# A change to a kernel

A Trainium2 kernel in Tile. Each change is traced through the code before it is run; then its result is given, and at the end why.

## The inputs

From the reference program:

~~~python
D_MODEL = 1024
BATCH = 1
SEQ = 512
DEPTH = 1
CHUNK = 64
PLE_DIM = 256
BRANCH_WIDTH = D_MODEL // 2
N_BRANCH = 4
SG_BLOCK = 128
SG_GROUPS = 4
SG_WIDTH = BRANCH_WIDTH
GLA_HEADS = 4
GLA_DK = 64
GLA_DV = BRANCH_WIDTH // GLA_HEADS
GLA_RANK = 16
GLA_TAU = 16.0
ATT_HEADS = 8
ATT_HD = BRANCH_WIDTH // ATT_HEADS
ATT_BAND = 9
MAX_REL = 256
REL_TABLE = CHUNK + MAX_REL
CONV_WIDTH = BRANCH_WIDTH
CONV_K = 31
D_FF = 4 * D_MODEL
EPS = 1e-6
NEG_INF = -1e30
IN_SPLITS = (SG_WIDTH, SG_WIDTH,
             GLA_HEADS * GLA_DK, GLA_HEADS * GLA_DK, GLA_HEADS * GLA_DV, GLA_HEADS * GLA_DV, GLA_RANK,
             ATT_HEADS * ATT_HD, ATT_HEADS * ATT_HD, ATT_HEADS * ATT_HD,
             CONV_WIDTH, CONV_WIDTH)
IN_COLS = 2 * SG_WIDTH + 2 * GLA_HEADS * GLA_DK + 2 * GLA_HEADS * GLA_DV + GLA_RANK + 3 * ATT_HEADS * ATT_HD + 2 * CONV_WIDTH
kernel_name = "hybrid_gated_branch_streaming_encoder"
_drawn_inputs = setup_inputs
def setup_inputs(seed: int = 0) -> dict:
    key = jax.random.key(seed)
    ks = iter(jax.random.split(key, 40))
    def nrm(shape, scale):
        return scale * jax.random.normal(next(ks), shape, jnp.float32)
    def gain(shape):
        return 1.0 + nrm(shape, 0.05)
    L = DEPTH
    return {
        "x": nrm((BATCH, SEQ, D_MODEL), 1.0),
        "p": nrm((DEPTH, BATCH, SEQ, PLE_DIM), 1.0),
        "norm1_g": gain((L, D_MODEL)),
        "w_in": nrm((L, D_MODEL, IN_COLS), D_MODEL ** -0.5),
        "sg_ln_g": gain((L, SG_WIDTH)),
        "sg_ln_b": nrm((L, SG_WIDTH), 0.02),
        "sg_w": nrm((L, SG_GROUPS, SG_BLOCK, SG_BLOCK), SG_BLOCK ** -0.5),
        "sg_b": 1.0 + nrm((L, SG_GROUPS, SG_BLOCK), 0.1),
        "gla_w_a2": nrm((L, GLA_RANK, GLA_HEADS * GLA_DK), GLA_RANK ** -0.5),
        "gla_b_a": nrm((L, GLA_HEADS * GLA_DK), 0.1),
        "gla_norm_g": gain((L, GLA_HEADS * GLA_DV)),
        "att_rel_bias": nrm((L, ATT_HEADS, REL_TABLE), 0.5),
        "conv_dw_w": nrm((L, CONV_K, CONV_WIDTH), CONV_K ** -0.5),
        "conv_dw_b": nrm((L, CONV_WIDTH), 0.02),
        "conv_ln_g": gain((L, CONV_WIDTH)),
        "conv_ln_b": nrm((L, CONV_WIDTH), 0.02),
        "w_branch": nrm((L, N_BRANCH, BRANCH_WIDTH, D_MODEL), BRANCH_WIDTH ** -0.5),
        "w_gate": nrm((L, N_BRANCH, D_MODEL, D_MODEL), D_MODEL ** -0.5),
        "b_gate": nrm((L, N_BRANCH, D_MODEL), 0.02),
        "w_out": nrm((L, D_MODEL, D_MODEL), D_MODEL ** -0.5),
        "norm2_g": gain((L, D_MODEL)),
        "w_ff1": nrm((L, D_MODEL, D_FF), D_MODEL ** -0.5),
        "w_ff2": nrm((L, D_FF, D_MODEL), D_FF ** -0.5),
        "norm3_g": gain((L, D_MODEL)),
        "w_ple_gate": nrm((L, D_MODEL, D_MODEL), D_MODEL ** -0.5),
        "b_ple_gate": nrm((L, D_MODEL), 0.02),
        "w_ple": nrm((L, PLE_DIM, D_MODEL), PLE_DIM ** -0.5),
        "final_g": gain((D_MODEL,)),
    }
def setup_inputs(seed=0):
    import zlib
    import numpy as np
    out = dict(_drawn_inputs(seed))
    spreads = {}
    factors = {'sg_ln_g': 4.318,
     'sg_ln_b': 21.851,
     'gla_b_a': 4.424,
     'gla_norm_g': 3.877,
     'conv_dw_b': 4.948,
     'conv_ln_g': 3.456,
     'conv_ln_b': 8.0,
     'b_gate': 8.0,
     'norm3_g': 36.272,
     'b_ple_gate': 200.0,
     'sg_b': 3.862,
     'att_rel_bias': 4.308}
    for name, (base, spread) in spreads.items():
        noise = np.random.default_rng([zlib.crc32(name.encode()), seed]).standard_normal(out[name].shape)
        drawn = base * np.exp(spread * noise) if base else spread * noise
        out[name] = __import__('jax').numpy.asarray(drawn.astype(out[name].dtype))
    for name, factor in factors.items():
        out[name] = (out[name] * factor).astype(out[name].dtype)
    return out
~~~

## The kernel

This version passes the check below. Parts that the changes do not touch are left out, as marked.

~~~python
from contextlib import ExitStack
import concourse.bass as bass
import concourse.tile as tile
from concourse import mybir
F32 = mybir.dt.float32
F32R = mybir.dt.float32r
I32 = mybir.dt.int32
AF = mybir.ActivationFunctionType
OP = mybir.AluOpType
PSUM = bass.MemoryType.PSUM
S = 512
D = 1024
BW = 512
EPS = 1e-6
NKD = D // 128
NKB = BW // 128
DFF = 4096
CONV_K = 31
SPLITS = (512, 512, 256, 256, 512, 512, 16, 512, 512, 512, 512, 512)
NAMES = ("sg_u", "sg_v", "g_q", "g_k", "g_v", "g_r", "g_a", "a_q", "a_k", "a_v", "c_a", "c_g")
COL = {}
_o = 0
for _n, _w in zip(NAMES, SPLITS):
    COL[_n] = _o
    _o += _w
VEC = {}
_o = 0
for _n, _w in (("n1", 8), ("n2", 8), ("n3", 8), ("dwb", 4), ("slg", 4), ("glag", 4), ("clg", 4), ("clb", 4),
               ("bg", 32), ("dww", 4 * CONV_K)):
    VEC[_n] = _o
    _o += _w
NVEC = _o
HALF0 = VEC["glag"]
W_SLOTS = 5
LEAD = 3
RAW = 4
FILL = 0.85
WARM = 4
E_SLOTS = 26
PAD = 16
SUMS = {"Q1": ("11",), "Q2": ("21",), "Q5": ("11", "12"), "Q6": ("11", "12", "22"), "Q7": ("12", "22"),
        "Q3": ("22",), "Q4": ("11", "12", "22", "21")}
ONTO = {"Q5": "Q1", "Q6": "Q5", "Q4": "Q6"}
ORDER = "Q1 F0 Q2 F1 Q5 F2 F3 Q6 F4 F5 Q7 F6 Q3 F7 Q4".split()
ORDER_LAST = "Q1 Q5 Q2 U0 Q6 Q3 Q7 U1 Q4".split()
MAKE = {"Q1": "s1", "Q2": "s2", "Q5": "s3", "F3": "s4", "Q6": "n22", "F5": "next a11", "Q4": "next a12"}
MAKE_LAST = {"Q1": "a12", "Q5": "s2", "Q2": "s4", "U0": "s3", "Q6": "n22"}
USES = {"Q1": "a11", "Q2": "a12", "Q5": "s1", "Q6": "s2", "Q7": "s3", "Q3": "s4", "Q4": "n22"}
GATES = ((1, 0), (1, 1), (0, 0), (0, 1), (3, 0), (3, 1))
GATE_SUMS = {"Q5": ("11", "12"), "Q1": ("11",), "Q6": ("11", "12", "22"), "Q2": ("21",), "Q7": ("12", "22"),
             "Q3": ("22",), "Q4": ("11", "12", "22", "21")}
GATE_ONTO = {"Q6": "Q5", "Q4": "Q6"}
GATE_ORDER = "Q5 Q1 B0 B1 Q6 Q2 Q3 Q7 B2 B3 Q4".split()
def gate_steps():
    out = []
    for i, e in enumerate(GATES + (None,)):
        for p in GATE_ORDER:
            if p in ("B0", "B1"):
                out.append((p, GATES[i - 1]) if i else ("S", 2 + int(p[1])))
            elif e is not None:
                out.append((p, e))
    return out
def layout():
    out = []
    loads = []
    at = {}
    def flush():
        for i in range(len(at.setdefault("done", [])), len(out)):
            at["done"].append(i)
            loads.append(((i,), out[i][-1], None))
    tok = lambda n: [("tok", "w_in", COL[n], 512, (2 * i, 2 * i + 1), 1024) for i in range(4)]
    ch = lambda n, m: ("ch", "w_in", COL[n] + 128 * m, 1024)
    out += tok("a_v")
    out += [("gka", i, 816 if i < 2 else 544) for i in range(3)]
    out += tok("g_v")
    for m in range(4):
        out += [ch("a_q", m), ch("a_k", m)]
    for m in range(4):
        out += [ch("c_g", m), ch("c_a", m)]
    out += [ch("g_q", m) for m in range(2)]
    out += [ch("g_r", m) for m in range(4)]
    def branch(n):
        for m in range(8):
            out.append(("gate", n, m, 1024))
            if m % 2 == 0:
                out.append(("br", n, m // 2, 1024))
    branch(2)
    out += tok("sg_v")
    out += [ch("sg_u", m) for m in range(2)]
    flush()
    last = {}
    blocks = {}
    for p, e in gate_steps():
        if p == "S":
            out.append(ch("sg_u", e))
            flush()
        elif p[0] == "B":
            if int(p[1]) % 2 == 0:
                out.append(("br", e[0], 2 * e[1] + int(p[1]) // 2, 1024))
                flush()
        else:
            if p == "Q5":
                for b in ("11", "12", "21", "22"):
                    blocks[b] = len(out)
                    out.append(("gblock", *e, int(b[0]) - 1, int(b[1]) - 1, 1024))
                    at["done"].append(blocks[b])
            old = GATE_ONTO.get(p)
            new = GATE_SUMS[p][len(GATE_SUMS[old]) if old else 0:]
            loads.append((tuple(blocks[b] for b in new), 1024, last[old] if old else None))
            last[p] = len(loads) - 1
    out += [("ch", "w_out", 128 * m, 1024) for m in range(8)]
    flush()
    ff1 = lambda g, m: ("ch", "w_ff1", 1024 * g + 128 * m, 1024)
    out += [ff1(0, m) for m in range(8)]
    flush()
    for g in range(4):
        blocks = {}
        for e in ("11", "12", "21", "22"):
            for h in range(2):
                blocks[e, h] = len(out)
                out.append(("ff2", g, int(e[0]) - 1, int(e[1]) - 1, h, 1024))
                at["done"].append(blocks[e, h])
        last = {}
        for e in ORDER if g < 3 else ORDER_LAST:
            if e[0] == "F":
                out.append(ff1(g + 1, int(e[1])))
                flush()
            elif e[0] == "U":
                out.append(("tok", "w_ple", 512 * int(e[1]), 512, (0, 1), 1024))
                flush()
            else:
                for h in range(2):
                    old = ONTO.get(e) if g < 3 or e != "Q5" else None
                    new = SUMS[e][len(SUMS[old]) if old else 0:]
                    loads.append((tuple(blocks[n, h] for n in new), 1024, last[old, h] if old else None))
                    last[e, h] = len(loads) - 1
    for half in range(2):
        out += [("tok", "w_ple_gate", 512 * half, 512, (2 * i, 2 * i + 1), 1024) for i in (2, 3, 0, 1)]
    flush()
    return out, loads
PIECES, LOADS = layout()
BY_DMA = {j for j, (srcs, n, onto) in enumerate(LOADS) if PIECES[srcs[0]][0] in ("gate", "br") and PIECES[srcs[0]][1] == 2
          or PIECES[srcs[0]][1:3] == ("w_in", COL["sg_v"])}
GROWN = {e[2] for e in LOADS if e[2] is not None}
def build(tc, x, w, vec, wa2, sgw, rows, rb, pt, out):
    nc = tc.nc
    PE, ACT, DVE, POOL = nc.tensor, nc.scalar, nc.vector, nc.gpsimd
    ctx = ExitStack()
    gpool = ctx.enter_context(tc.tile_pool(name="sb", bufs=1, reuse_waits="tile"))
    ppool = ctx.enter_context(tc.tile_pool(name="ps", bufs=1, space=PSUM))
    ctx.enter_context(tc.manual_schedule())
    early = ExitStack()
    epool = early.enter_context(tc.tile_pool(name="early", bufs=1, reuse_waits="tile"))
    attention = ExitStack()
    apool = attention.enter_context(tc.tile_pool(name="attention", bufs=1, reuse_waits="tile"))
    cnt = [0]
    cost = {"pe": 0.0, "dve": 0.0}
    def name(p):
        cnt[0] += 1
        return f"{p}{cnt[0]}"
    def U(dt=F32):
        return epool.tile([128, 512], dt, tag="u", bufs=E_SLOTS, name=name("u"))
    def X(dt=F32R):
        return gpool.tile([128, 512], dt, tag="x", bufs=16, name=name("x"))
    def H(dt=F32):
        return gpool.tile([128, 512], dt, tag="h", bufs=8, name=name("h"))
    def V():
        return gpool.tile([128, 512], F32, tag="v", bufs=3, name=name("v"))
    def bank():
        return ppool.tile([128, 512], F32, tag="bank", bufs=8, name=name("b"))
    def small(n):
        return gpool.tile([128, n], F32, tag=f"s{n}", bufs=8, name=name("s"))
    def size(ap):
        n = 1
        for d in ap.shape[1:]:
            n *= d
        return n
    def tt(o, a, b, op):
        cost["dve"] += 125 + 1.095 * size(o)
        return DVE.tensor_tensor(o, a, b, op=op)
    def stt(o, a, s, b, op0, op1):
        cost["dve"] += (125 if isinstance(s, float) else 190) + 1.095 * size(o)
        return DVE.scalar_tensor_tensor(o, a, s, b, op0=op0, op1=op1)
    def ts(o, a, s1, s2, op0, op1=None):
        cost["dve"] += 125 + 0.83 * size(o)
        if op1 is None:
            return DVE.tensor_scalar(o, a, s1, None, op0=op0)
        return DVE.tensor_scalar(o, a, s1, s2, op0=op0, op1=op1)
    def copy(o, a, **k):
        return ACT.activation(o, a, AF.Copy, **k)
    def mm(o, l, r, start, stop, **k):
        n = max(size(r), 256)
        cost["pe"] += n / 2.4 * (1 if r.dtype == F32R else 4) + 13
        PE.matmul(o, l, r, start=start, stop=stop, **k)
    def transpose(o, i):
        cost["pe"] += 110
        PE.transpose(o, i, ident)
    def split(src, slot=None):
        hi, lo = (slot or U)(F32R), (slot or U)(F32R)
        copy(hi, src)
        tt(lo, src, hi.bitcast(F32), OP.subtract)
        return hi, lo
    def splits(srcs):
        his, los = [X() for _ in srcs], [X() for _ in srcs]
        for hi, src in zip(his, srcs):
            copy(hi, src)
        for hi, lo, src in zip(his, los, srcs):
            tt(lo, src, hi.bitcast(F32), OP.subtract)
        return list(zip(his, los))
    def col(n, i):
        return vecs[:, VEC[n] + i:VEC[n] + i + 1]
    ident = gpool.tile([128, 128], F32, name="ident")
    later = gpool.tile([128, 128], F32, name="later")
    jp = gpool.tile([128, 128], I32, name="jp")
    mean = gpool.tile([128, 128], F32, name="mean")
    ind = gpool.tile([128, 2], F32, name="ind")
    ones = gpool.tile([128, 1], F32, name="ones")
    mhalf = gpool.tile([128, 16], F32, name="mhalf")
    vecs = gpool.tile([128, NVEC], F32, name="vecs")
    sq3 = gpool.tile([128, 2, 4], F32, name="sq3")
    gpool.tile([128, PAD], F32, name="pad")
    warm = U()
    raws, parts, grown = {}, {}, {}
    late = {}
    state = {"dma": 0, "split": 0}
    def load_piece():
        j = state["dma"]
        if j >= len(LOADS):
            return
        srcs, n, onto = LOADS[j]
        if onto is None:
            if j in GROWN:
                t = late["pool"].tile([128, 1024], F32, tag="grow", bufs=late["grow"], name=name("grow"))
            else:
                t = gpool.tile([128, 1024], F32, tag="raw", bufs=RAW, name=name("raw"))
            for a, b in ((0, 512), (512, n)) if j == 0 else ((0, n),):
                nc.sync.dma_start(t[:, a:b], w[srcs[0], :, a:b])
            srcs = srcs[1:]
        else:
# ... lines 240 to 246 left out
    def split_piece(between=None):
# ... lines 248 to 250 left out
        hi = gpool.tile([128, 1024], F32R, tag="wh", bufs=W_SLOTS, name=name("wh"))
        lo = gpool.tile([128, 1024], F32R, tag="wl", bufs=W_SLOTS, name=name("wl"))
# ... lines 253 to 261 left out
                tt(lo[:, a:b], t[:, a:b], hi[:, a:b].bitcast(F32), OP.subtract)
        parts[j] = (hi, lo)
        state["split"] += 1
        while state["dma"] < min(state["split"] + RAW, len(LOADS)) and (LOADS[state["dma"]][2] or 0) < state["split"]:
            load_piece()
    def prefetch(last, lead, most=2):
        k = 0
        while state["split"] < len(LOADS) and state["split"] <= last + lead:
            if state["split"] > last and k >= most:
                break
            split_piece()
            k += 1
    side = []
    filler = []
    def advance(point="start"):
        for e in list(side):
            if e[2] != point:
                continue
            if e[1] > 0:
                e[1] -= 1
                continue
            try:
                r = next(e[0])
                e[1:] = (0, r) if isinstance(r, str) else (r or 0, "start")
            except StopIteration:
                side.remove(e)
    def start(g, wait=0, first=False):
        side.insert(0 if first else len(side), [g, wait, "start"])
    def fill():
        while filler and cost["dve"] < FILL * cost["pe"]:
            try:
                next(filler[0])
            except StopIteration:
                filler.pop(0)
    now = [None]
    def middle():
        advance("mid")
        prefetch(*now[0])
    def step(last, mms, evac, own=True, lead=LEAD):
        prefetch(last, 0)
        now[0] = (last, lead)
        advance()
        b = bank() if own else None
        mms(b)
        fill()
        if evac is not None:
            evac(b)
        return b
    def tok_steps(key, pieces, xs, nw, after, counts=None, lead=LEAD):
        bs = [bank() for _ in range(4)]
        k0 = 0
        for i in range(pieces):
            n = counts[i] if counts else 2
            def mms(_, i=i, n=n, k0=k0):
                for k in range(n):
                    if k == n // 2:
                        middle()
                    for tb in range(4):
                        tok_mm(bs[tb][:, :nw], base[key] + i, k, tb, xs[k0 + k], nw, k0 + k == 0, k0 + k == NKD - 1)
            step(base[key] + i, mms, None, own=False, lead=lead)
            k0 += n
        for tb in range(4):
            after(tb, bs[tb])
    def ch_mm(b, j, xs, c0=0, width=128):
        hi, lo = parts[j]
        n = len(xs)
        sl = lambda t, k: t[:, k * width + c0:k * width + c0 + 128]
        seq = []
        for k in range(n - 1):
            seq += [(hi, k, 0), (hi, k, 1)]
        seq += [(lo, k, 0) for k in range(n - 1)]
        seq += [(hi, n - 1, 0), (hi, n - 1, 1), (lo, n - 1, 0)]
        for i, (t, k, q) in enumerate(seq):
            if i == len(seq) // 2:
                middle()
            mm(b, sl(t, k), xs[k][q], i == 0, i == len(seq) - 1)
    def tok_mm(o, j, i, tb, xk, nw, first, last, c0=0, cn=None):
        hi, lo = parts[j]
        c = slice(i * nw + c0, i * nw + c0 + (cn or nw))
        t = slice(tb * 128, tb * 128 + 128)
        mm(o, xk[0][:, t], hi[:, c], first, False)
        mm(o, xk[0][:, t], lo[:, c], False, False)
        mm(o, xk[1][:, t], hi[:, c], False, last)
    def power(ms, n):
        r = small(n)
        POOL.tensor_tensor(r, ms, mhalf[:, :n], op=OP.pow)
        return r
    def token_stats(b, ss, n=4, c0=0):
        for tb in range(4):
            mm(b[:, c0 + tb:c0 + tb + 1], ss[:, tb * 128:tb * 128 + 128], ones, True, True)
    def spread(r, c0=0):
        b = bank()
        for tb in range(4):
            transpose(b[:, tb * 128:tb * 128 + 128], r[:, c0 + tb:c0 + tb + 1].to_broadcast([128, 128]))
        return b
    def row(i):
        t = U()
        nc.sync.dma_start(t, bass.AP(tensor=rows.tensor, offset=rows.offset + i * 512, ap=[[0, 128], [1, 512]]))
        return t
    POOL.iota(jp, pattern=[[1, 128]], base=0, channel_multiplier=-1)
    DVE.memset(warm, 0.0)
    ACT.activation(ones, warm[:, 0:1], AF.Exp)
    DVE.memset(ones, 1.0)
    xs_raw = []
    def load_x():
        t = H()
        nc.sync.dma_start(t, x[len(xs_raw)])
        xs_raw.append(t)
    load_x()
    nc.sync.dma_start(vecs, vec)
    load_piece()
    load_x()
    load_x()
    load_piece()
    load_x()
    load_x()
    load_piece()
    load_x()
    load_x()
    load_x()
    load_piece()
    b = bank()
    for i in range(WARM):
        PE.matmul(b[:, 0:256], warm[:, 0:128], warm[:, 0:256], start=True, stop=True)
    DVE.tensor_scalar(ident, jp, 0.0, None, op0=OP.is_equal)
    DVE.memset(mhalf, -0.5)
    base = {}
    j = 0
    for key, n in (("a_v", 4), ("gka", 3), ("g_v", 4), ("qk", 8), ("conv", 8), ("g_q", 2), ("g_r", 4), ("br2", 12),
                   ("sg_v", 4), ("sg_u", 2)):
        base[key] = j
        j += n
    for p, e in gate_steps():
        if p not in ("B1", "B3"):
            base[p, e] = j
            j += 1
    for key, n in (("w_out", 8), ("ff", 8)):
        base[key] = j
        j += n
    for g in range(4):
        for e in ORDER if g < 3 else ORDER_LAST:
            base[e, g] = j
            j += 2 if e[0] == "Q" else 1
    for key in ("ple0", "ple1"):
        base[key] = j
        j += 4
    assert j == len(LOADS)
    ss = None
    xg = []
    vb = [bank() for _ in range(4)]
    xn = []
    st = {}
    for k in range(NKD):
        def scaled(k=k):
            hi, lo = U(F32R), U(F32R)
            copy(hi, xs_raw[k], scale=col("n1", k))
            stt(lo, xs_raw[k], col("n1", k), hi.bitcast(F32), OP.mult, OP.subtract)
            xg.append((hi, lo))
        if k == 0:
            scaled()
        if k % 2 == 0 or k > 4:
            split_piece(scaled if k > 4 else None)
        if k and k <= 4 or k > 4 and len(xg) == k:
            scaled()
        sq = U()
        ACT.activation(sq, xs_raw[k], AF.Square)
        if ss is None:
            ss = sq
        else:
            n_ = U()
            POOL.tensor_tensor(n_, ss, sq, op=OP.add)
            ss = n_
        if k == NKD - 1:
            b = bank()
            token_stats(b, ss)
            ms = small(4)
            ts(ms, b[:, 0:4], 1.0 / D, EPS, OP.mult, OP.add)
            r1 = power(ms, 4)
        for tb in range(4):
            tok_mm(vb[tb], k // 2, k % 2, tb, xg[k], 512, k == 0, k == NKD - 1)
        if k == NKD - 2:
            DVE.memset(ind, 0.0)
            DVE.memset(ind[0:64, 0:1], 1.0 / 16)
            DVE.memset(ind[64:128, 1:2], 1.0 / 16)
            DVE.memset(mean, 1.0 / BW)
            DVE.tensor_scalar(later, jp, 0.0, 1.0 / 16, op0=OP.is_lt, op1=OP.mult)
            DVE.memset(later[64:128, 0:64], 0.0)
            ts(vecs[:, HALF0:], vecs[:, HALF0:], 0.5, None, OP.mult)
    av = []
    for tb in range(4):
        av.append([])
        for i in range(2):
            t = U(F32R)
            v = t.rearrange("p (h q d) -> p h q d", h=4, q=2)
            src = vb[tb][:, i * 256:i * 256 + 256].rearrange("p (h d) -> p h d", h=4)
            copy(v[:, :, 0], src, scale=r1[:, tb:tb + 1])
            stt(v[:, :, 1], src, r1[:, tb:tb + 1], v[:, :, 0].bitcast(F32), OP.mult, OP.subtract)
            av[tb].append(t)
    def normalise():
        b = spread(r1)
        r1b = U()
        copy(r1b, b)
        yield
        for k in range(0, NKD, 2):
            ts_ = [U(), U()]
            for i in range(2):
                stt(ts_[i], xs_raw[k + i], col("n1", k + i), r1b, OP.mult, OP.mult)
            xn.extend(splits(ts_))
            yield
    wa2t = U()[0:33, 0:256]
    nc.sync.dma_start(wa2t, wa2)
    pads = []
    gk, gv, gq, gs, yb = [], [], [], [], [None] * 4
    alr = epool.tile([128, 64], F32, name="alr")
    def gla():
        b = bank()
        for tb in range(4):
            transpose(b[0:16, tb * 128:tb * 128 + 128], alr[:, tb * 16:tb * 16 + 16])
        at = U()
        POOL.memset(at[0:32], 0.0)
        copy(at[0:16], b[0:16])
        POOL.memset(at[32:33], 1.0)
        yield
        la = []
        for i in range(2):
            z = bank()
            for q in range(2):
                tb = 2 * i + q
                mm(z[:, q * 256:q * 256 + 256], at[0:33, tb * 128:tb * 128 + 128], wa2t, True, True)
            la.append(z)
        es = []
        for i in range(2):
            e = U()
            ACT.activation(e, la[i], AF.Abs)
            es.append(e)
        for e in es:
            ACT.activation(e, e, AF.Exp, scale=-1.0)
        for i in range(2):
            ACT.activation(es[i], es[i], AF.Ln, bias=1.0)
            stt(es[i], la[i], 0.0, es[i], OP.min, OP.subtract)
        la = es
        yield 1
        kd = []
        tot = bank()
        for i in range(2):
            b = bank()
            mm(b, later, la[i], True, True)
            e = U()
            ACT.activation(e, b, AF.Exp)
            tt(e, e, gk[i], OP.mult)
            kd.append(e)
        for tb in range(4):
            for pr in range(2):
                c = pr * 8 + tb * 2
                mm(tot[:, c:c + 2], la[tb // 2][:, (tb % 2) * 256 + pr * 128:(tb % 2) * 256 + pr * 128 + 128],
                   ind, True, True)
        dec = small(16)
        ACT.activation(dec, tot[:, 0:16], AF.Exp)
        yield 1
        while not pads:
            yield
        sts = []
        for c in range(8):
            tb, r0 = c // 2, 64 * (c % 2)
            b = bank()
            s = U()
            qq = [slice(pr * 256, pr * 256 + 256) for pr in range(2)]
            for pr, q in enumerate(qq):
                mm(b[:, q], kd[tb // 2][r0:r0 + 64, (tb % 2) * 256 + pr * 128:(tb % 2) * 256 + pr * 128 + 128],
                   gv[tb][r0:r0 + 64, q], True, True)
            for pr, q in enumerate(qq):
                if c:
                    stt(s[:, q], sts[-1][:, q], dec[:, pr * 8 + c:pr * 8 + c + 1], b[:, q], OP.mult, OP.add)
                else:
                    copy(s[:, q], b[:, q])
            sts.append(s)
            if c % 2:
                yield
        while len(gs) < 4:
            yield
        on = []
        for tb in range(4):
            o = [bank(), bank()]
            for c in (2 * tb, 2 * tb + 1):
                for h in range(4):
                    pr, r0 = h // 2, 64 * (h % 2)
                    mm(o[h % 2][64 * (c % 2):64 * (c % 2) + 64, pr * 128:pr * 128 + 128],
                       gq[pr][r0:r0 + 64, c * 64:c * 64 + 64],
                       sts[c][r0:r0 + 64, pr * 256 + (h % 2) * 128:pr * 256 + (h % 2) * 128 + 128], True, True)
            q, t = U(), U()
            ms = small(4)
            for i in range(2):
                ACT.activation(q[:, i * 256:i * 256 + 256], o[i][:, :256], AF.Square)
            cost["dve"] += 600
            DVE.tensor_reduce(ms, q.rearrange("p (h e) -> p h e", h=4), axis=mybir.AxisListType.X, op=OP.add)
            ts(ms, ms, 1.0 / 128, EPS, OP.mult, OP.add)
            r = power(ms, 4)
            for i in range(2):
                tt(t[:, i * 256:i * 256 + 256].rearrange("p (h e) -> p h e", h=2),
                   o[i][:, :256].rearrange("p (h e) -> p h e", h=2),
                   r[:, 2 * i:2 * i + 2, None].to_broadcast([128, 2, 128]), OP.mult)
            on.append(t)
            yield
        yield 1
        for h in range(4):
            b = bank()
            for tb in range(4):
                transpose(b[:, tb * 128:tb * 128 + 128], on[tb][:, ((h % 2) * 2 + h // 2) * 128:][:, :128])
            y = U()
            stt(y, b, col("glag", h), gs[h], OP.mult, OP.mult)
            yb[h] = split(y, H)
            if h % 2:
                yield
    start(normalise(), 0)
    def after(tb, b):
        if tb % 2 == 0:
            gk.append(H())
        copy(gk[-1][:, (tb % 2) * 256:(tb % 2) * 256 + 256], b[:, 0:256], scale=r1[:, tb:tb + 1])
        copy(alr[:, tb * 16:tb * 16 + 16], b[:, 256:272], scale=r1[:, tb:tb + 1])
    tok_steps("gka", 3, xg, 272, after, (3, 3, 2))
    start(gla(), 1, True)
    def after(tb, b):
        t = H()
        copy(t, b, scale=r1[:, tb:tb + 1])
        gv.append(t)
    tok_steps("g_v", 4, xg, 512, after)
    xg = xs_raw = None
    qs, ks_, ysum, yc = {}, {}, {}, [None] * 4
    order = (3, 2, 0, 1)
    at_q = {3: (0, 0), 2: (1, 0), 0: (1, 384), 1: (2, 0)}
    at_k = {0: (0, 0), 1: (1, 0), 3: (1, 384), 2: (2, 0)}
    def rel_load(h):
        m = V()
        nc.sync.dma_start(m, bass.AP(tensor=rb.tensor, offset=rb.offset + h * 639, ap=[[1, 128], [1, 512]]))
        rels[h] = m
    rels = {}
    for h in range(2):
        rel_load(h)
    def stacked(b, scale):
        t = apool.tile([128, 2, 512], F32R, tag="stack", bufs=6, name=name("stack"))
        for i in range(2):
            copy(t[0:64, i], b[64 * i:64 * i + 64], scale=scale)
        for i in range(2):
            stt(t[64:128, i], b[64 * i:64 * i + 64], scale, t[0:64, i].bitcast(F32), OP.mult, OP.subtract)
        return t
    def swapped(s):
        t = apool.tile([128, 2, 512], F32R, tag="stack", bufs=6, name=name("stack"))
        POOL.dma_start(t[0:64], s[64:128])
        POOL.dma_start(t[64:128], s[0:64])
        return t
    def head(h):
        hp, r0 = divmod(h, 2)
        r0 *= 64
        if h < 6:
            rel_load(h + 2)
        yield "mid"
        rel = rels.pop(h)
        POOL.memset(rel[0:64, 0:64], -1e30)
        q1, q2, k1 = (t[:, h % 2] for t in (*qs[hp], ks_[hp]))
        p = [U() for _ in range(3)]
        mx, nmx, sm, rc = small(4), small(4), small(4), small(4)
        sc = [bank() for _ in range(3)]
        def rows_of(t, b_):
            i, c = at_q[b_]
            return t[i][:, c:c + 128 * (b_ + 1)]
        for b_ in order:
            o = rows_of(sc, b_)
            n = 128 * (b_ + 1)
            tq = slice(b_ * 128, b_ * 128 + 128)
            mm(o, q1[:, tq], k1[:, 0:n], True, False)
            mm(o, q2[:, tq], k1[:, 0:n], False, True)
        for b_ in order:
            n = 128 * (b_ + 1)
            cost["dve"] += 80 + 1.05 * n
            DVE.tensor_tensor_reduce(out=rows_of(p, b_), in0=rows_of(sc, b_), in1=rel[:, 0:n][:, ::-1],
                                     scale=1.0, scalar=-3e38, op0=OP.add, op1=OP.max,
                                     accum_out=mx[:, b_:b_ + 1])
        ts(nmx, mx, -1.0, None, OP.mult)
        yield
        for b_ in order:
            pb = rows_of(p, b_)
            ACT.activation(pb, pb, AF.Exp, bias=nmx[:, b_:b_ + 1], accum_out=sm[:, b_:b_ + 1])
        yield "mid"
        DVE.reciprocal(rc, sm)
        for b_ in order:
            pb = rows_of(p, b_)
            ts(pb, pb, rc[:, b_:b_ + 1], None, OP.mult)
        yield
        tp = [bank() for _ in range(3)]
        for jb in (0, 1, 3, 2):
            i, c = at_k[jb]
            for b_ in range(jb, 4):
                transpose(tp[i][:, c + (b_ - jb) * 128:c + (b_ - jb) * 128 + 128],
                          rows_of(p, b_)[:, jb * 128:jb * 128 + 128])
        th, tl = [], []
        for i, n in ((0, 512), (1, 512), (2, 256)):
            hi, lo = U(F32R), U(F32R)
            copy(hi[:, :n], tp[i][:, :n])
            tt(lo[:, :n], tp[i][:, :n], hi[:, :n].bitcast(F32), OP.subtract)
            th.append(hi)
            tl.append(lo)
        yield
        o = bank()
        for jb in range(4):
            i, c = at_k[jb]
            n = 512 - 128 * jb
            v = av[jb][h // 4][:, (h % 4) * 128:(h % 4) * 128 + 128]
            dst = o[:, 128 * jb:512]
            mm(dst, v, th[i][:, c:c + n], jb == 0, False)
            mm(dst, v, tl[i][:, c:c + n], False, jb == 3)
# ... lines 672 to 681 left out
        def evac_q(b, hp=hp):
            t = stacked(b, 0.125)
            qs[hp] = (t, swapped(t))
        def evac_k(b, hp=hp):
            ks_[hp] = stacked(b, 1.0)
            start(head(2 * hp), 0)
            start(head(2 * hp + 1), 1)
# ... lines 689 to 691 left out
    def pair_split(pair, out):
        his, los = [U(F32R) for _ in pair], [U(F32R) for _ in pair]
        for hi, t in zip(his, pair):
            copy(hi, t)
        yield
        for hi, lo, t in zip(his, los, pair):
            tt(lo, t, hi.bitcast(F32), OP.subtract)
        out.extend(zip(his, los))
    acc = [None] * 4
    yd = []
    def taps():
        for t in range(CONV_K):
            for m in range(4):
                src = pads[m][:, t:t + 512]
                wc = vecs[:, VEC["dww"] + m * CONV_K + t:VEC["dww"] + m * CONV_K + t + 1]
                if t == 0:
                    acc[m] = U()
                    ts(acc[m], src, wc, col("dwb", m), OP.mult, OP.add)
                else:
                    stt(acc[m], src, wc, acc[m], OP.mult, OP.add)
                yield
        start(conv_norm(), 0)
# ... lines 714 to 758 left out
    for m in range(4):
        hold = {}
        def evac_g(b, hold=hold):
            t = U()
            ACT.activation(t, b, AF.Tanh, scale=0.5)
            hold["t"] = t
        def evac_a(b, hold=hold, m=m):
            t = epool.tile([128, 544], F32, name=f"pad{m}")
            DVE.memset(t[:, 0:CONV_K - 1], 0.0)
            stt(t[:, CONV_K - 1:CONV_K - 1 + 512], hold["t"], 1.0, b, OP.add, OP.mult)
            pads.append(t)
            if m == 3:
                filler.append(taps())
                cost["pe"] = cost["dve"] = 0.0
# ... lines 773 to 776 left out
        def evac(b):
            t = H()
            copy(t, b, scale=0.125)
            gq.append(t)
# ... lines 781 to 783 left out
        def evac(b):
            t = U()
            ACT.activation(t, b, AF.Tanh, scale=0.5)
            stt(t, t, 1.0, b, OP.add, OP.mult)
            gs.append(t)
# ... lines 789 to 791 left out
    def wait_for(ready):
        while side and not ready():
            advance()
            advance("mid")
    def merge(m, th, b, last=False):
        if merged[m] is None:
            merged[m] = U()
            stt(merged[m], th, 1.0, b, OP.add, OP.mult)
        else:
            stt(th, th, 1.0, b, OP.add, OP.mult)
            tt(merged[m], merged[m], th, OP.add)
        if last:
            hi, lo = U(F32R), U(F32R)
            copy(hi, merged[m], scale=0.5)
            stt(lo, merged[m], 0.5, hi.bitcast(F32), OP.mult, OP.subtract)
            merged[m] = (hi, lo)
    def gate_tanh(o, i, n, m):
        ACT.activation(o, i, AF.Tanh, scale=0.5, bias=col("bg", n * 8 + m))
    def branch(n, key, ys):
        j = base[key]
        for m in range(8):
            gj = j + (m // 2) * 3 + (0 if m % 2 == 0 else 2)
            bj = j + (m // 2) * 3 + 1
            gb = step(max(gj, bj), lambda b, gj=gj: ch_mm(b, gj, xn), None)
            def evac(b, m=m, gb=gb):
                th = U()
                gate_tanh(th, gb, n, m)
                merge(m, th, b)
            step(max(gj, bj), lambda b, bj=bj, m=m: ch_mm(b, bj, ys, c0=(m % 2) * 128, width=256), evac)
    wait_for(lambda: yc[3] is not None)
    attention.close()
    mpool = late["pool"] = early.enter_context(tc.tile_pool(name="gates", bufs=1, reuse_waits="tile"))
# ... lines 824 to 826 left out
    def quarter(i, k, q, f):
        return xn[4 * k + f][q][:, 256 * i:256 * i + 256]
    def combine():
        def parts_of(n, src):
            t = mpool.tile([128, 2, 4, 256], F32R, name=n)
            for h in range(2):
                copy(t[:, 0, 2 * h:2 * h + 2], src[h])
            yield "mid"
            for h in range(2):
                tt(t[:, 1, 2 * h:2 * h + 2], src[h], t[:, 0, 2 * h:2 * h + 2].bitcast(F32), OP.subtract)
            yield
            xsum[n] = [[t[:, q, f] for q in range(2)] for f in range(4)]
        va = [t.rearrange("p (k t) -> p k t", k=2) for t in x4]
        vt = mpool.tile([128, 2, 512], F32, tag="gb", bufs=1, name=name("vb"))
        vb = [vt[:, h].rearrange("p (k t) -> p k t", k=2) for h in range(2)]
        def add(v, f, i, k, op):
            o = v[f // 2][:, f % 2]
            for q in range(2):
                tt(o, o, quarter(i, k, q, f).bitcast(F32), op)
        def difference(v, f, a, b):
            o = v[f // 2][:, f % 2]
            tt(o, quarter(*a, 0, f).bitcast(F32), quarter(*b, 0, f).bitcast(F32), OP.subtract)
            tt(o, o, quarter(*a, 1, f).bitcast(F32), OP.add)
            tt(o, o, quarter(*b, 1, f).bitcast(F32), OP.subtract)
# ... lines 851 to 865 left out
    def last_sum():
        for f in range(4):
            copy(quarter(1, 0, 0, f), x4[f // 2][:, 256 * (f % 2):256 * (f % 2) + 256])
        yield "mid"
        for f in range(4):
            tt(quarter(1, 0, 1, f), x4[f // 2][:, 256 * (f % 2):256 * (f % 2) + 256],
               quarter(1, 0, 0, f).bitcast(F32), OP.subtract)
        xsum["s4"] = [[quarter(1, 0, q, f) for q in range(2)] for f in range(4)]
# ... lines 874 to 880 left out
    def sg_norm(tb, t):
        bs, ag, sh = small(6), small(2), small(1)
        DVE.bn_stats(bs, t)
        DVE.bn_aggr(ag, bs)
        ts(sh, ag[:, 1:2], EPS, None, OP.add)
        r = power(sh, 1)
        yield
        ts(t, t, ag[:, 0:1], r, OP.subtract, OP.mult)
    def sg_bias():
        yield 1
        b = bank()
        for g in range(4):
            mm(b[:, g * 128:g * 128 + 128], rowt[0][:, g * 128:g * 128 + 128], sgt[:, g, :], True, True)
        tt(rowt[1], rowt[1], b, OP.add)
# ... lines 895 to 909 left out
    def after(tb, b):
        t = U()
        ACT.activation(t, b, AF.Gelu_apprx_tanh)
        vn.append(t)
        start(sg_norm(tb, t), tb)
    start(sg_bias(), 0)
    tok_steps("sg_v", 4, xn, 512, after)
    def sg_u(m, j):
        def evac(b):
            t = U()
            ACT.activation(t, b, AF.Gelu_apprx_tanh)
            su.append(t)
            if m == 3:
                start(sg_mix(), 0)
                start(last_sum(), 0, True)
        step(j, lambda b: ch_mm(b, j, xn), evac)
# ... lines 926 to 930 left out
    def load_residual():
        for m in range(8):
            t = H()
            nc.sync.dma_start(t, x[m])
            xr.append(t)
            yield
# ... lines 937 to 941 left out
    def gate_product(p, e):
# ... lines 943 to 959 left out
        def evac(_):
            b = gb[bk]
            b2 = b.rearrange("p (m t) -> p m t", m=2)
            if p == "Q1":
                ga[e] = mpool.tile([128, 2, 512], F32, tag="ga", bufs=2, name=name("ga"))
                copy(ga[e][:, :, 0:256], b2)
            elif p == "Q5":
                gc[e] = mpool.tile([128, 2, 512], F32, tag="gb", bufs=1, name=name("gb"))
# ... lines 968 to 987 left out
    def branch_product(m, e):
        n, u = e
        j = base[f"B{m // 2 * 2}", e]
        if m == 2 and u == 0:
            wait_for(done[n])
        th = (ga, gc)[m // 2][e][:, m % 2]
        step(j, lambda b: ch_mm(b, j, ys_of[n], c0=(m % 2) * 128, width=256),
             lambda b: merge(4 * u + m, th, b, last=n == 3))
# ... lines 996 to 1006 left out
    def add_square(t):
        q = U() if ssq["s"] is not None else V()
        ACT.activation(q, t, AF.Square)
        if ssq["s"] is None:
            ssq["s"] = q
        else:
            tt(ssq["s"], ssq["s"], q, OP.add)
    def scaled_split(t, g):
        hi, lo = X(), X()
        copy(hi, t, scale=g)
        stt(lo, t, g, hi.bitcast(F32), OP.mult, OP.subtract)
        return hi, lo
    for m in range(8):
        def evac(b, m=m):
            h = xr[m]
            tt(h, h, b, OP.add)
            hg.append(scaled_split(h, col("n2", m)))
            hs.append(h)
            add_square(h)
# ... lines 1026 to 1033 left out
    lpool = late["pool"] = ctx.enter_context(tc.tile_pool(name="late", bufs=1, reuse_waits="tile"))
    rn = {}
    def norm_stats():
        b = bank()
        token_stats(b, ssq["s"])
        ms = small(4)
        ts(ms, b[:, 0:4], 1.0 / D, EPS, OP.mult, OP.add)
        r = power(ms, 4)
        ssq["s"] = None
        yield
        b = spread(r)
        t = V()
        copy(t, b)
        rn["n2"] = t
    start(norm_stats(), 1)
    held = []
    act = {}
    def ff_evac(b, g, m):
        held.append((b, g, m))
        if "n2" in rn:
            while held:
                ff_one(*held.pop(0))
    def ff_one(b, g, m):
        if m % 4 == 0:
            act[g, m // 4] = lpool.tile([128, 4, 512], F32, tag="act", bufs=3, name=name("act"))
        a = act[g, m // 4][:, m % 4]
        stt(a, b, 0.0, rn["n2"], OP.max, OP.mult)
        ACT.activation(a, a, AF.Square)
    ht = {}
    def to_tokens():
        for half in range(2):
            for tb in range(4):
                b = bank()
                for k in range(4):
                    transpose(b[:, k * 128:k * 128 + 128], hs[half * 4 + k][:, tb * 128:tb * 128 + 128])
                t = ht[tb, half] = lpool.tile([128, 512], F32, tag="ht", bufs=8, name=name("ht"))
                copy(t, b)
                yield
        hs.clear()
    combos = {}
    def block(g, i, k):
        return act[g, k][:, :, 256 * i:256 * i + 256]
    def make(g, n):
# ... lines 1077 to 1083 left out
        else:
            if n in ("s1", "s3"):
                combos[n] = lpool.tile([128, 4, 256], F32, tag=n, bufs=1, name=name(n))
# ... lines 1087 to 1095 left out
        t = lpool.tile([128, 2, 4, 256], F32R, tag="combo", bufs=4, name=name("combo"))
# ... lines 1097 to 1107 left out
    CHAIN = {"Q1": 1, "Q2": 1, "Q5": 3, "Q3": 3, "Q6": 2, "Q7": 2, "Q4": 2}
    first_q = {}
    def add_to(tb, half, b, op=OP.add):
        tt(ht[tb, half], ht[tb, half], b, op)
    def spread_q1(i, t):
        add_to(i, 1, t, OP.subtract)
        add_to(2 + i, 1, t, OP.subtract)
        add_to(2 + i, 0, t)
# ... lines 1116 to 1176 left out
    def embedding(half):
        j = base[f"U{half}", 3]
        t = lpool.tile([128, 4, 512], F32, tag="act", bufs=3, name=name("act"))
        bs = [bank() for _ in range(4)]
        def mms(_):
            for tb in range(4):
                if tb == 2:
                    middle()
                for k in range(2):
                    tok_mm(bs[tb], j, k, tb, ptt[k], 512, k == 0, k == 1)
                copy(t[:, tb], bs[tb])
                ups[tb, half] = t[:, tb]
        step(j, mms, None, own=False)
    hg3 = [None] * 8
    def to_channels(k):
        b = bank()
        for tb in range(4):
            transpose(b[:, tb * 128:tb * 128 + 128], ht[tb, k // 4][:, (k % 4) * 128:(k % 4) * 128 + 128])
        hg3[k] = scaled_split(b, col("n3", k))
    def squares(half):
        for tb in range(4):
            q = V()
            ACT.activation(q, ht[tb, half], AF.Square, accum_out=sq3[:, half, tb:tb + 1])
# ... lines 1200 to 1231 left out
    def gate_stats():
        ms = small(4)
        tt(ms, sq3[:, 0], sq3[:, 1], OP.add)
        ts(ms, ms, 1.0 / D, EPS, OP.mult, OP.add)
        rn["n3"] = power(ms, 4)
# ... lines 1237 to 1239 left out
    zt = [lpool.tile([128, 4, 512], F32, tag="combo", bufs=4, name=name("z")) for _ in range(2)]
    def gate(tb, half, b, c=slice(0, 512)):
        z = zs[tb, half] = zt[half][:, tb, c]
        stt(z, b[:, c], rn["n3"][:, tb:tb + 1], rowp[half][:, c], OP.mult, OP.add)
        ACT.activation(z, z, AF.Tanh, scale=0.5)
    def embed(tb, half, c=slice(0, 512)):
        z = zs.pop((tb, half))
        stt(z, z, 1.0, ups[tb, half][:, c], OP.add, OP.mult)
        h = ht[tb, half][:, c]
        stt(h, z, 0.5, h, OP.mult, OP.add)
        a = small(1)
        ACT.activation(z, h, AF.Square, accum_out=a)
        return a
    rms = {}
    def add_sum(tb, a, last=False):
        e = small(1)
        ts(e, a, 1.0 / D, sums.get(tb, EPS), OP.mult, OP.add)
        sums[tb] = e
        if last:
            rms[tb] = power(e, 1)
    def send(tb, half, c):
        nc.sync.dma_start(out[0, tb * 128:tb * 128 + 128, half * 512 + c.start:half * 512 + c.stop], ht[tb, half][:, c])
    def gained(tb, half, c=slice(0, 512)):
        tt(ht[tb, half][:, c], ht[tb, half][:, c], rowp[2 + half][:, c], OP.mult)
    def finish(tb, half, c=slice(0, 512), gain=True):
        o = ht[tb, half][:, c]
        if gain:
            stt(o, o, rms[tb], rowp[2 + half][:, c], OP.mult, OP.mult)
        else:
            copy(o, o, scale=rms[tb])
        send(tb, half, c)
    late_k = (4, 5, 6, 7, 0, 1, 2, 3)
    def channels():
        for i in range(0, 4, 2):
            to_channels(i)
            to_channels(i + 1)
            yield
# ... lines 1277 to 1279 left out
        def mms(_, i=i):
            for q in range(2):
                if q:
                    middle()
                for tb in range(4):
                    tok_mm(bs[tb], base["ple0"] + i, q, tb, hg3[late_k[2 * i + q]], 512, i + q == 0, i + q == 4 and q == 1)
# ... lines 1286 to 1289 left out
    def second(tb, b, c0=0, cn=512):
        for k in range(NKD):
            if cn == 512 and k == NKD // 2:
                middle()
            tok_mm(b[:, c0:c0 + cn], base["ple1"] + k // 2, k % 2, tb, hg3[late_k[k]], 512, k == 0, k == NKD - 1, c0, cn)
# ... lines 1295 to 1330 left out
def kernel(**inputs):
# ... lines 1332 to 1338 left out
    def parts_first(m):
        return m.reshape(-1, 128, m.shape[1]).transpose(1, 0, 2)
# ... lines 1341 to 1384 left out
    args = [nc.dram_tensor(k, v.shape, F32, kind="ExternalInput").ap() for k, v in arrays.items()]
    args.append(nc.dram_tensor("out", (1, S, D), F32, kind="ExternalOutput").ap())
# ... lines 1387 to 1391 left out
~~~

## The check

Each version is built for the chip and then run in the instruction-level simulator with its race detector on. The run must end, and the outputs must be finite and agree with the reference within bounds. A version can fail by a data race, a semaphore race, a deadlock, NaN or inf, wrong values, a read of memory that it has not written, or a refusal by the build. The simulator fills memory that was never written with NaN and refuses most reads of bytes that still belong to an earlier tile. Tile gives a tile its slot at its first write; tiles of one tag take their slots in the order in which the code first writes them, while other ready work may be reordered; a deadlock over slots is found when the kernel is built. The race detector takes semaphore waits and drains, with what follows from them, as order. Queue order serves between TensorE's matmuls and transposes, except in the row-tile case below; on another engine it does not order a compute instruction's write after an earlier compute instruction's read, whatever the distance. It also counts as data races, when nothing orders them, two engines on one PSUM bank and 32-partition quadrant, reads included; two matmuls from different row tiles of one tiling mode into one bank and quadrant; and two Pool instructions in which different Q7 cores both read or both write the same 16 partitions, the cores being counted from each operand's start partition. A wait on an engine's compute instruction covers its earlier compute instructions. Most reads of SBUF or PSUM bytes last written under another tensor's name are refused, padding included.

## Change 1, to the kernel above

~~~diff
--- before.py
+++ after.py
@@ -36,7 +36,7 @@
 RAW = 4
 FILL = 0.85
 WARM = 4
-E_SLOTS = 26
+E_SLOTS = 22
 PAD = 16
 SUMS = {"Q1": ("11",), "Q2": ("21",), "Q5": ("11", "12"), "Q6": ("11", "12", "22"), "Q7": ("12", "22"),
         "Q3": ("22",), "Q4": ("11", "12", "22", "21")}
~~~

### Trace

1. Hunk 1 (the only one): `E_SLOTS` goes from 26 to 22. It sets `bufs` of tag "u" in `epool`, one [128, 512] tile of 2 KiB per partition per slot. No shape, index, bank or semaphore is edited, and the pool shrinks by 8 KiB per partition, so no space sum is needed.

2. How many "u" tiles live through the first loop? `scaled` writes `hi, lo = U(F32R), U(F32R)` for k = 0 to 7. At k = 0 that is 2, at k = 4 it is 10, at k = 7 it is 16. `warm` dies after the warm-up matmuls. `sq`, `n_` and `ss` add at most 3, giving 19 of 22. The last `ss` dies at `token_stats`. The first loop fits.

3. Which of these 16 die before `av`? None: `tok_steps("gka", 3, xg, ...)` and `tok_steps("g_v", 4, xg, ...)` both read every xg pair. The first release is xg[0], after its g_v matmuls on all four banks in step k = 0.

4. Then `av` runs: 4 tb times 2 halves, `t = U(F32R)`, kept for the heads. Trips tb = 0, 1, 2 take slots 17 to 22. At tb = 3, i = 0 the demand is 23. With 22 slots, `copy(v[:, :, 0], src, ...)` for av[3][0] has to wait until xg[0] is released by g_v step 0. With 26 slots this point needs only 24.

5. A demand above the count is not by itself a fault. At 26: av brings 24, `wa2t` 25, `r1b` 26, and the first `ts_` pair of `normalise` asks for 27 and 28 in gka step 1. That passes, so its wait must be satisfiable. It is: vb's four banks are already evacuated, gka holds four, `spread`'s bank is freed by `copy(r1b, b)`, and g_v's four banks fit in the eight. Splits reach j = 5 in the loop (k = 0, 2, 4, 5, 6, 7), and gka step 0's middle reaches last + lead = 4 + 3 = 7, so g_v's first piece is split before the `ts_` pair. PE can run gka and g_v step 0, releasing xg[0] and xg[1], four slots.

6. Can g_v step 0 run likewise while av[3][0] waits? Banks: `vb[3]` stays held, because its evacuation is the blocked instruction (1). gka's `bs` hold 4. `spread(r1)` in `normalise` writes one bank, whose reader `copy(r1b, b)` writes a "u" tile that comes after av[3][0] in tag order, so it is held too (1). That is 6 of `bufs=8`. g_v needs 4, and `for tb in range(4)` touches all four at k = 0; only 2 are free.

7. Could gka's four banks be evacuated first? gka's `after` writes `gk.append(H())`. Tag "h" has `bufs=8`, and the eight `load_x` tiles fill it. xs_raw[0] is last read by `stt(ts_[i], xs_raw[k + i], ...)` in `normalise`. `ts_` are "u" tiles, first written after av[3], `wa2t` and `r1b`. So gk[0] cannot get a slot, and gka's first two banks cannot be evacuated; nor the other two, since gk[1] needs an H slot as well.

8. The ring closes: av[3][0] waits for xg[0]; xg[0] waits for g_v step 0 on four banks; those banks wait for gka's evacuation or for `vb[3]` and `spread`; gka's evacuation waits for an H slot; that slot waits for `ts_`; `ts_` stands behind av[3][0] in tag "u". Does reordering other ready work escape it? Order within a tag is fixed, and every member of the ring is a slot or data dependence, so no. Strict queue order only tightens it: ACT itself would stop at av[3][0] ahead of gka's copies.

9. Do left-out lines matter? Parts of `split_piece` and `load_piece` are left out; extra "u" tiles there could only raise the demand, and their printed tiles use "wh", "wl", "raw" and "grow". Later phases (heads, conv, gla) share the same tag but come after the block. No data race arises, since releases are still waited for.

10. Forecast: the cut leaves 22 slots for 24 tiles held together at `av`, and the wait cannot be met because bank and H releases lie behind the same tag. This is certain on every schedule and met first, at build time as a slot deadlock. The build's refusal for space does not apply, as the pool shrinks.

Verdict before the run: it deadlocks (chance of passing: 3 in 100).

### Result

The version deadlocked.

~~~text
DeadlockException: Deadlock detected!
Tile u77_351 (needed by I-352, InstActivation from kernel.py::190) is waiting for a slot of tag 'u' of pool 'early' (bufs=22); all of that tag's slots are held by u19_121, u20_122, u25_147, u26_148, u32_173, u33_174, u36_193, u37_194, u43_219, u44_220, u49_241, u50_242, u56_267, u57_268, u63_300, u64_301, u71_333, u72_336, u73_339, u74_342, u75_345, u76_348.
If the tiles on a line above must be live at the same time, raise bufs= for their tag or give some of them another tag.
  line 1387, in kernel: with tile.TileContext(nc) as tc:
~~~

## Why change 1 failed

Another version passed the same check. Against the failing version:

~~~diff
--- before.py
+++ after.py
@@ -36,7 +36,7 @@
 RAW = 4
 FILL = 0.85
 WARM = 4
-E_SLOTS = 22
+E_SLOTS = 26
 PAD = 16
 SUMS = {"Q1": ("11",), "Q2": ("21",), "Q5": ("11", "12"), "Q6": ("11", "12", "22"), "Q7": ("12", "22"),
         "Q3": ("22",), "Q4": ("11", "12", "22", "21")}
@@ -459,7 +459,7 @@
             av[tb].append(t)
     def normalise():
         b = spread(r1)
-        r1b = U()
+        r1b = V()
         copy(r1b, b)
         yield
         for k in range(0, NKD, 2):
@@ -468,7 +468,7 @@
                 stt(ts_[i], xs_raw[k + i], col("n1", k + i), r1b, OP.mult, OP.mult)
             xn.extend(splits(ts_))
             yield
-    wa2t = U()[0:33, 0:256]
+    wa2t = V()[0:33, 0:256]
     nc.sync.dma_start(wa2t, wa2)
     pads = []
     gk, gv, gq, gs, yb = [], [], [], [], [None] * 4
~~~

The message names tag 'u' of pool 'early', `bufs=22`, and lists 22 holders. By name order they are likely the 16 tiles of `xg` (u19 to u64; `hi, lo = U(F32R), U(F32R)`, k = 0 to 7) and the first six `av` tiles (u71 to u76). u77, needed by an InstActivation, is then `av[3][0]`, written by `copy(v[:, :, 0], src, ...)`.

No holder can leave first. `xg` is read again by `tok_steps("gka", 3, xg, ...)` and `tok_steps("g_v", 4, xg, ...)`; `av` is kept for the heads. The earliest release, `xg[0]`, needs g_v step 0 on four banks. Of `bufs=8`, `vb[3]` keeps one, gka four, and `spread(r1)` one, because `r1b` is a later "u" tile. gka's evacuation needs an H slot, freed only by `stt(ts_[i], xs_raw[k + i], ...)`, whose outputs are again "u" tiles behind u77.

The deciding rule comes from the code and the stated slot rule: first writes within a tag keep code order, and 16 + 8 = 24 exceeds 22, so `av[3][0]` has to wait; the ring above is why that wait never ends. The message confirms the wait; it does not print the bank and H part of the ring.

Hunk 1 restores `E_SLOTS = 26`, room for all 24 and two more, which cures the cause. Hunks 2 and 3 move `r1b` and `wa2t` to tag "v"; the kernel before the change passed at 26 with both in tag "u", so the cure does not need them. Counts 23 to 25 were not run.

On a chip. The build stops while the instructions are being ordered, so no program exists and nothing reaches a chip.

The trace in hindsight. Step 4 decided it: slots 17 to 22 for `av` trips tb = 0, 1, 2, then "the demand is 23" at `av[3][0]`; the holder list, 16 plus six, agrees. Steps 6 to 8 supplied why the wait is never met: six banks taken, two free, four needed. The recount agrees: eight `load_x` tiles fill tag "h", six splits reach j = 5, and base gka 4 plus lead 3 gives 7, g_v's first piece.

The result settles the doubt about the 22-slot wait; the message does not show the ring through banks and H slots. Step 5 leaned partly on the passing kernel to call the 26-slot wait satisfiable, then gave the path. Step 9 noted left-out lines of `split_piece` and `load_piece`; the verdict did not need them. No second fault was named.

To carry over. When a change lowers the slot count of a tag, count the tiles of that tag that are live together at the widest point, then check whether the first release needs PSUM banks or other slots held up by later tiles of the same tag.
